# A change to a kernel

A Trainium2 kernel in raw Bass. Each change is traced through the code before it is run; then its result is given, and at the end why.

## The inputs

From the reference program:

~~~python
D_MODEL = 1024
BATCH = 1
SEQ = 128
DEPTH = 2
DEC_BATCH = 1
DEC_SEQ = 256
PAST_LEN = 128
GRID_W = 64
HEAD_DIM = 64
N_HEADS_NA = 8
WIN_ROWS = 8
WIN_COLS = 16
N_HEADS_SWA = 4
N_KV_SWA = 2
SWA_RADIUS = 128
SWA_BLOCK = 128
N_HEADS_RET = 4
RET_CHUNK = 128
CTX_Q_BLOCK = 128
WIDTH_NA = N_HEADS_NA * HEAD_DIM
WIDTH_SWA = N_HEADS_SWA * HEAD_DIM
WIDTH_KV_SWA = N_KV_SWA * HEAD_DIM
WIDTH_RET = N_HEADS_RET * HEAD_DIM
IN_SPLITS = (WIDTH_NA, WIDTH_NA, WIDTH_NA, WIDTH_SWA, WIDTH_KV_SWA, WIDTH_KV_SWA,
             WIDTH_RET, WIDTH_RET, WIDTH_RET, WIDTH_RET, D_MODEL, D_MODEL, D_MODEL)
IN_COLS = sum(IN_SPLITS)
N_GROUPS = 4
EXPERTS_PER_GROUP = 4
N_EXPERTS = N_GROUPS * EXPERTS_PER_GROUP
TOP_K_EXPERT = 2
D_EXPERT = D_MODEL // 4
ROPE_BASE = 10000.0
EPS = 1e-6
kernel_name = "hybrid_dit_natten_swa_retention_hmoe_step"
F32 = jnp.float32
~~~

The reference program's inputs, by name, type and shape:

~~~text
x_prompt: float32 [1, 128, 1024]
x_sample: float32 [1, 256, 1024]
c: float32 [1, 1024]
cache_na_k: float32 [1, 2, 8, 128, 64]
cache_na_v: float32 [1, 2, 8, 128, 64]
cache_swa_k: float32 [1, 2, 2, 128, 64]
cache_swa_v: float32 [1, 2, 2, 128, 64]
state_ret: float32 [1, 2, 2, 4, 64, 64]
c_ctx: float32 [1024]
ada_w: float32 [2, 1024, 6144]
ada_b: float32 [2, 6144]
norm1_g: float32 [2, 1024]
norm2_g: float32 [2, 1024]
w_in: float32 [2, 1024, 6144]
na_rpb: float32 [2, 8, 15, 31]
swa_sink: float32 [2, 4]
ret_decay: float32 [2, 2, 4]
ret_norm_g: float32 [2, 256]
w_br_na: float32 [2, 512, 1024]
w_br_swa: float32 [2, 256, 1024]
w_br_ret: float32 [2, 256, 1024]
w_out: float32 [2, 1024, 1024]
router_group_w: float32 [2, 1024, 4]
router_group_b: float32 [2, 4]
router_expert_w: float32 [2, 1024, 16]
router_expert_b: float32 [2, 16]
w_gate: float32 [2, 16, 1024, 256]
w_up: float32 [2, 16, 1024, 256]
w_down: float32 [2, 16, 256, 1024]
final_norm_g: float32 [1024]
~~~

## The kernel

This version passes the check below. Parts that the changes do not touch are left out, as marked.

~~~python
from contextlib import ExitStack
import numpy as np
import concourse.bass as bass
from concourse import mybir
F32 = mybir.dt.float32
U32 = mybir.dt.uint32
I32 = mybir.dt.int32
ALU = mybir.AluOpType
ACT = mybir.ActivationFunctionType
AX_X = mybir.AxisListType.X
P = 128
D = 1024
DEPTH = 2
TILES = 3
TOK = TILES * P
KT = D // P
GRID_W = 64
HD = 64
HEADS_NA, HEADS_SWA, KV_SWA, HEADS_RET = 8, 4, 2, 4
WIN_COLS, WIN_ROWS = 16, 8
RPB_W = 2 * WIN_COLS - 1
RPB = (2 * WIN_ROWS - 1) * RPB_W
GRID_ROWS = 256 // GRID_W
N_EXP, N_GRP, D_EXP = 16, 4, 256
IN_COLS = 6144
EPS = 1e-6
NEG = -1e30
EXTRA = 5
BLOCKS = N_EXP + EXTRA
QA, KA, VA, QS, KS, VS, QR, KR, VR, GR = 0, 512, 1024, 1536, 1792, 1920, 2048, 2304, 2560, 2816
Z_COLS = 3072
CH = 256
SLOTS = 4
Z_CHUNKS = Z_COLS // CH
G_CHUNKS = (IN_COLS - Z_COLS) // CH
LAYER_CHUNKS = 6 * 4 + Z_CHUNKS + G_CHUNKS + 4 + 4 + 2 * N_EXP + N_EXP
SLOT_LOADS = 16 * LAYER_CHUNKS // SLOTS
BIAS_W = P + 6 * GRID_W + P
C_IDENT, C_COS, C_SIN = 0, 128, 192
C_COLMASK = 256
C_SWAMASK = 320
C_POS = 1088
C_IOTA = 1092
C_TURN = 1108
C_BEFORE = 1236
C_ONE = 1364
C_BLOCK = 1365
C_IOTA5 = 1381
C_END = 1461
C_MASKF, C_MASKB, C_DIFFF, C_DIFFB = 1461, 1589, 1717, 1845
C_ALL = 1973
# ... lines 52 to 86 left out
def build(nc, a, out):
    ctx = ExitStack()
    with ctx:
        def sb(name, shape):
            return ctx.enter_context(nc.sbuf_tensor(name, shape, F32))
        def sem(name):
            return ctx.enter_context(nc.semaphore(name))
# ... lines 94 to 121 left out
        bias = biasT[:, :].rearrange("p (h c) -> p h c", c=BIAS_W)
        oT = biasT[:, 0:KT * TOK].rearrange("p (b n) -> p b n", n=TOK)
        gb = sb("gb", [P, 2, D])
        mrow = sb("mrow", [2, 2 * D])
        work = sb("work", [P, 15 * 256])
        sbuf_s = work[:, 0:3072].rearrange("p (g h c) -> p g h c", g=2, h=4)
        pT = work[:, 3072:3840].rearrange("p (b c) -> p b c", b=2)
# ... lines 129 to 138 left out
        cond = sb("cond", [P, KT, 2])
# ... lines 140 to 168 left out
        nmx = sb("nmx", [P, 2, 4])
        den = sb("den", [P, 2, 4])
        rden = sb("rden", [P, 2, 4])
        sk = sb("sk", [P, 2, 4])
# ... lines 173 to 175 left out
        slot_i = ctx.enter_context(nc.sbuf_tensor("slot_i", [P, 2, TILES], U32))
        extra_i = ctx.enter_context(nc.sbuf_tensor("extra_i", [1, 8], I32))
        fing = biasT[:, 0:D]
        ps = ctx.enter_context(nc.psum_tensor("ps", [P, 8, 512], F32))
        ident = cst[:, C_IDENT:C_IDENT + P]
        init_loaded = sem("init_loaded")
        INIT_LOADS = 7
        SMALL_L = 16 * 27
# ... lines 184 to 189 left out
        adab_loaded = sem("adab_loaded")
        ADA = 12
        ada_row = sem("ada_row")
        mod_psum, MODP = sem("mod_psum"), 2
        mod_ready, MODR = sem("mod_ready"), 4
        gb_psum, GB = sem("gb_psum"), 8
        gb_ready = sem("gb_ready")
        x_ready, XR = sem("x_ready"), 2
        ssq_ready, SSQ = sem("ssq_ready"), 6
        pool_step = sem("pool_step")
        POOL_L = 3
# ... lines 201 to 208 left out
        KV_L = 5 * 16
        rot_act = sem("rot_act")
        rot_dve = sem("rot_dve")
        RD = 6
# ... lines 213 to 217 left out
        BIAS_L = 2 + HEADS_NA
        s_psum, SU = sem("s_psum"), 36
        s_ready = sem("s_ready")
        nmax_ready, NG = sem("nmax_ready"), 9
        exp_ready = sem("exp_ready")
        sink_exp = sem("sink_exp")
        pt_psum = sem("pt_psum")
        pT_ready = sem("pT_ready")
        pv_done = sem("pv_done")
# ... lines 227 to 243 left out
        GT = 24
# ... lines 245 to 278 left out
        DVE_CHAIN = 132
# ... lines 280 to 283 left out
        GROUPS = [(t, kind) for t in range(TILES) for kind in range(3)]
        SCALED = (0, 1, 2, 3, 8, 9, 13, 14)
        POSITION = [0, 2, 1, 3]
        SEG = {}
        n = 0
        for name, count in (("ada0", 8), ("z", Z_CHUNKS), ("g", G_CHUNKS), ("ada2", 4), ("br", 4), ("out", 4),
                            ("ada3", 8), ("ada5", 4), ("moe", 3 * N_EXP)):
            SEG[name] = n
            n += count
        BR_EXTRA = 32
        SLOT_LAYER = SLOT_LOADS + BR_EXTRA
        def moe_seq(u):
            return 0 if u < 0 else 2 + 3 * u
        def moe_down_seq(u):
            return 3 * (u + 1) + 4
        def blocks(l, i, u):
            return l * N_EXP + i * 4 + (u + 1)
        passed = sem("passed")
        def wait_apart(eng, semaphore, value):
            eng.wait_ge(semaphore, value)
            eng.sem_inc(passed, 1)
        INTER = {1: (3, 0), 2: (4, 1)}
# ... lines 306 to 318 left out
            def put(slot, src, l, seq):
                sp.wait_ge(chunk_done, l * LAYER_CHUNKS + (seq + 1))
                sp.dma_start(ring[:, slot] if src.shape[1] == KT else
                             ring[:, slot].rearrange("p k c -> p (k c)").rearrange("p (j n) -> p j n", n=D),
                             src).then_inc(slot_loaded[slot], 16)
            with sp.Fori(0, DEPTH) as l:
                seq = [0]
                def columns(w, first, count, rows="(p k) c -> p k c"):
                    base = seq[0]
                    with sp.Fori(0, count // SLOTS) as i:
                        for s in range(SLOTS):
                            col = sp.snap(i * (SLOTS * CH) + (first + s * CH))
                            kw = {"k": KT} if rows.startswith("(p k)") else {"p": P}
                            src = w[bass.ds(l, 1)].rearrange("a r c -> (a r) c").rearrange(rows, **kw)[:, :, bass.ds(col, CH)]
                            put(s, src, l, i * SLOTS + (base + s))
                    seq[0] += count
# ... lines 335 to 348 left out
                def expert(name, e, slot, i, n):
                    w = a[name].rearrange("l e r c -> (l e) r c")[bass.ds(e, 1)]
                    w = w.rearrange("a (p j) c -> p (a j) c", j=2) if name == "w_down" else \
                        w.rearrange("a (p k) c -> p (a k) c", k=KT)
                    put(slot, w, l, i * 12 + (SEG["moe"] + n))
# ... lines 354 to 356 left out
                def step(i, u):
                    n = moe_seq(u)
                    e = sp.snap(l * N_EXP + i * 4 + (u + 1))
                    expert("w_gate", e, n % SLOTS, i, n)
                    expert("w_up", e, (n + 1) % SLOTS, i, n + 1)
                    before = sp.snap(l * N_EXP + i * 4 + u)
                    expert("w_down", before, (n + 2) % SLOTS, i, n + 2)
# ... lines 364 to 391 left out
        def _(pe):
            def loaded(seg, l, i, s, more=0):
                first = 16 * (SEG[seg] // SLOTS + 1 + more) + (BR_EXTRA if SEG[seg] >= SEG["br"] else 0)
                pe.wait_ge(slot_loaded[s], l * SLOT_LAYER + i * 16 + first)
            def columns_of_mod(l, section, which):
                pe.wait_ge(ada_row, l * ADA + 2 * section + 4 + 1)
                for sec in range(2):
                    for k in range(KT):
                        mm = pe.matmul(ps[:, 4, (sec * KT + k) * 2:(sec * KT + k) * 2 + 2],
                                       mrow[0:2, sec * D + k:(sec + 1) * D:KT], cst[0:2, C_IDENT:C_IDENT + 2],
                                       start=True, stop=True)
                mm.then_inc(mod_psum, 1)
            def broadcast_gate(l, section):
                pe.wait_ge(ada_row, l * ADA + 2 * section + 2 + 1)
                for cnd in range(2):
                    for half in range(2):
                        pe.matmul(ps[:, 4 + 2 * cnd + half, :], cst[0:2, C_IDENT + cnd:C_IDENT + cnd + 1].to_broadcast([2, P]),
                                  mrow[0:2, half * 512:(half + 1) * 512], start=True, stop=True).then_inc(gb_psum, 1)
            def norm_transposes(l, which):
                pe.wait_ge(mod_ready, l * MODR + 2 * which + 2)
                pe.wait_ge(xn_ready, l * XN + 3 * which + 3)
                for k in range(KT):
                    for t in range(TILES):
                        mm = pe.transpose(ps[:, k, t * P:(t + 1) * P], xn[:, t, k:D:KT], ident)
                    mm.then_inc(xT_psum, 1)
                pe.wait_ge(hT_dve, l * HT + 8 * which + 8)
                wait_apart(pe, hT_act, l * HT + 8 * which + 8)
            pe.wait_ge(init_loaded, 16 * INIT_LOADS)
            pe.wait_ge(init_dve, 3)
            with pe.Fori(0, DEPTH) as l:
                def ada_rows(seg, section, count, b0=0):
                    wait_apart(pe, ada_row, l * ADA + 2 * section + 1)
                    with pe.Fori(0, count) as i:
                        pe.wait_ge(ada_row, l * ADA + i * 2 + 2 * section + 1)
                        for s in range(SLOTS):
                            loaded(seg, l, i, s)
                            for k in range(KT):
                                mm = pe.matmul(ps[0:2, b0 + s // 2, (s % 2) * CH:(s % 2 + 1) * CH], cond[:, k, :],
                                               ring[:, s, k, :], start=(k == 0), stop=(k == KT - 1))
                            mm.then_inc(chunk_done, 1)
                pe.wait_ge(x_ready, l * XR + 1)
                ada_rows("ada0", 0, 2)
                columns_of_mod(l, 0, 0)
                norm_transposes(l, 0)
                with pe.Fori(0, Z_CHUNKS // SLOTS) as i:
                    for s in range(SLOTS):
                        loaded("z", l, i, s)
                        b = 3 * (s % 2)
                        if s % 2 == 0:
                            pe.wait_ge(zt_dve, l * ZD + i * 2 + s // 2 + 1)
# ... lines 442 to 482 left out
                def heads_of(g):
                    t, kind = GROUPS[g]
                    for j in range(4):
                        if kind < 2:
                            h = 4 * kind + j
                            hp, qb, kb, cb = HD * (h % 2), h // 2, 4 + h // 2, h // 2
                            v0, vc = VA + h * HD, h
                        else:
                            pos = POSITION[j]
                            hp, qb, kb, cb = HD * (pos % 2), 8 + pos // 2, 10, 4
                            v0, vc = VS + (j // 2) * HD, 8 + j // 2
                        yield t, j, hp, qb, kb, cb, v0, vc
# ... lines 495 to 507 left out
                def prob_transposes(g, j):
                    t = GROUPS[g][0]
                    u = 4 * g + j
                    pe.wait_ge(exp_ready, l * SU + (u + 1))
                    if u >= 2:
                        pe.wait_ge(pT_ready, l * SU + (u - 1))
                    for c in range(1 if t == 0 else 3):
                        mm = pe.transpose(ps[:, 4 + u % 2, c * P:(c + 1) * P], sbuf_s[:, g % 2, j, c * P:(c + 1) * P], ident)
                    mm.then_inc(pt_psum, 1)
# ... lines 517 to 532 left out
                for g in range(NG):
# ... lines 534 to 536 left out
                    for j in range(4):
                        if j < 3:
                            prob_transposes(g, j + 1)
                        values(g, j)
                pe.wait_ge(o_ready, l * NG + NG)
                pe.wait_ge(kd_ready, l * 4 + 4)
                for i, t in enumerate((0, 0, 1, 2)):
# ... lines 544 to 584 left out
                            pe.wait_ge(gate_ready, l * GT + i * 8 + (b + 1))
                            for k in range(KT):
                                mm = pe.matmul(ps[:, b, 0:TOK], ring[:, s, k, j * P:(j + 1) * P], hT[:, k, :],
                                               start=(k == 0), stop=(k == KT - 1))
                            mm.then_inc(gate_psum if j == 0 else chunk_done, 1)
                pe.wait_ge(gate_ready, l * GT + GT + 8)
                ada_rows("ada2", 2, 1)
                broadcast_gate(l, 2)
                for j in range(KT):
                    s = j // 2
                    b = 3 * (j % 2)
                    if j % 2 == 0:
                        first = 16 * (SEG["br"] // SLOTS) + 48
# ... lines 598 to 613 left out
                    for t in range(TILES):
                        for k in range(KT):
                            mm = pe.matmul(ps[:, 3 * (s % 2) + t, 0:CH], zT[:, k, t * P:(t + 1) * P], ring[:, s, k, :],
                                           start=(k == 0), stop=(k == KT - 1))
                    mm.then_inc(chunk_done, 1)
                pe.wait_ge(out_read, l * 4 + 4)
                ada_rows("ada3", 3, 2)
                columns_of_mod(l, 3, 1)
                norm_transposes(l, 1)
                for t in range(TILES):
                    for k in range(KT):
                        mm = pe.matmul(ps[:, 0, t * 20:(t + 1) * 20], hT[:, k, t * P:(t + 1) * P], rw[:, k, :],
                                       start=(k == 0), stop=(k == KT - 1))
                mm.then_inc(lo_psum, 1)
                for t in range(TILES):
# ... lines 629 to 636 left out
                    pe.matmul(ps[:, 0, 64 + 16 * t:80 + 16 * t], cst[:, C_BEFORE:C_BEFORE + P], hotsum[:, t, :],
                              start=(t == 0), stop=True)
                for t in range(TILES):
                    mm = pe.matmul(ps[:, 0, 112:128], ones, hotsum[:, t, :], start=(t == 0), stop=(t == TILES - 1))
                mm.then_inc(rank_psum, 1)
                pe.wait_ge(h2_ready, l * TILES + TILES)
                ada_rows("ada5", 5, 1, 2)
                broadcast_gate(l, 5)
                def inputs_turned(i, u):
                    buf = (u + 1) % 4
                    pe.wait_ge(xg_loaded[buf], l * 64 + i * 16 + 16 * ((u + 1) // 4 + 1))
                    if u >= 0:
                        pe.wait_ge(hg_act, blocks(l, i, u))
                        pe.wait_ge(hg_dve, blocks(l, i, u))
                    for k in range(KT):
                        mm = pe.transpose(ps[:, k // 4, (k % 4) * P:(k % 4 + 1) * P], xg[:, buf, k * P:(k + 1) * P], ident)
                    mm.then_inc(xgT_psum, 1)
# ... lines 654 to 666 left out
                def activations_turned(i, u):
                    pe.wait_ge(a_made, blocks(l, i, u) + 2)
                    for j in range(2):
                        mm = pe.transpose(ps[:, 4, j * P:(j + 1) * P], act_a[:, (u + 1) % 2, j:CH:2], ident)
                    mm.then_inc(aT_psum, 1)
                def down(i, u, last=False):
                    pe.wait_ge(aTs_ready, blocks(l, i, u) + 1)
                    pe.wait_ge(y_act, blocks(l, i, u) + 1)
                    pe.wait_ge(y_dve, blocks(l, i, u) + 1)
                    n = 11 if last else moe_down_seq(u)
                    loaded("moe", l, i * 3, n % SLOTS, n // SLOTS)
                    w = ring[:, n % SLOTS].rearrange("p k c -> p (k c)").rearrange("p (j n) -> p j n", n=D)
                    for half in range(2):
                        for j in range(2):
                            mm = pe.matmul(ps[:, 5 + half, :], aTs[:, (u + 1) % 2, j, :], w[:, j, half * 512:(half + 1) * 512],
                                           start=(j == 0), stop=(j == 1))
                        mm.then_inc(y_psum if half == 0 else chunk_done, 1)
                pe.wait_ge(ada_row, l * ADA + ADA + 1)
                pe.wait_ge(gb_ready, l * GB + GB)
                inputs_turned(0, -1)
# ... lines 687 to 735 left out
        def _(dve):
            count = [0]
            def link(ins):
                count[0] += 1
                ins.then_inc(dve_chain, 1)
            def linked(l):
                dve.wait_ge(dve_chain, l * DVE_CHAIN + count[0])
            def bcast(ap, shape, axis):
                return ap.unsqueeze(axis).to_broadcast(shape)
# ... lines 745 to 752 left out
            dve.wait_ge(init_dve, 2)
            dve.tensor_scalar(cond[:, :, :], cond[:, :, :], 0.5, None, ALU.mult).then_inc(init_dve, 1)
            dve.wait_ge(act_init, 3)
            dve.scalar_tensor_tensor(out=lg[:, :], in0=lgt[:, 0, :], scalar=0.0, in1=lgt[:, 3, :],
# ... lines 757 to 774 left out
            dve.tensor_tensor(decv, decv, back, ALU.add).then_inc(init_dve, 1)
            dve.wait_ge(init_dve, 14)
            with dve.Fori(0, DEPTH) as l:
                def done(seg, n):
                    dve.wait_ge(chunk_done, l * LAYER_CHUNKS + (SEG[seg] + SLOTS) + n)
                def ada_rows(seg, which, count, b0=0):
                    wait_apart(dve, adab_loaded, l * 64 + 16 * (which + 1))
                    with dve.Fori(0, count) as i:
                        for b in range(2):
                            done(seg, i * SLOTS + 2 * (b + 1))
                            row = mrow[0:2, bass.ds(i * D + b * 512, 512)]
                            dve.tensor_tensor(row, row, ps[0:2, b0 + b, :], ALU.add).then_inc(ada_row, 1)
                def modulation_columns(which):
                    dve.wait_ge(mod_psum, l * MODP + which + 1)
                    dve.wait_ge(gains_loaded, l * 32 + 32)
                    v = ps[:, 4, 0:32].rearrange("p (s k c) -> p s k c", s=2, c=2)
                    dve.tensor_copy(shift[:, :, :], v[:, 0]).then_inc(mod_ready, 1)
                    dve.scalar_tensor_tensor(out=scale[:, :, :], in0=v[:, 1], scalar=1.0,
                                             in1=bcast(gain[:, which, :], [P, KT, 2], 2),
                                             op0=ALU.add, op1=ALU.mult).then_inc(mod_ready, 1)
                def norm(which):
                    dve.wait_ge(rstd_ready, l * RS + which + 1)
                    for t in range(TILES):
                        dve.tensor_scalar(xn[:, t, :], x[:, t, :], rstd[:, t:t + 1], None, ALU.mult).then_inc(xn_ready, 1)
                    dve.wait_ge(mod_ready, l * MODR + 2 * which + 2)
                    for k in range(0, KT, 2):
                        dve.wait_ge(xT_psum, l * XT + 8 * which + k + 1)
                        for c, (n0, n1) in enumerate(((0, P), (P, TOK))):
                            dve.tensor_scalar(hT[:, k, n0:n1], ps[:, k, n0:n1], scale[:, k, c:c + 1], shift[:, k, c:c + 1],
                                              ALU.mult, ALU.add).then_inc(hT_dve, 1)
                ada_rows("ada0", 0, 2)
                modulation_columns(0)
                norm(0)
                with dve.Fori(0, Z_CHUNKS // SLOTS) as i:
                    for s in (0, 2):
                        done("z", i * SLOTS + (s + 1))
                        dve.tensor_copy(zt[:, :, bass.ds(i * (SLOTS * CH) + s * CH, CH)],
                                        ps[:, 0:3, 0:CH]).then_inc(zt_dve, 1)
                for h in range(HEADS_NA):
                    dve.wait_ge(bias_psum, l * HEADS_NA + h + 1)
# ... lines 815 to 843 left out
                def maxima(g):
                    t, kind = GROUPS[g]
                    if g >= 2:
                        dve.wait_ge(pt_psum, l * SU + 4 * (g - 1))
                    for j in range(4):
                        wait_apart(dve, s_psum, l * SU + 4 * g + j + 1)
                        w = P if t == 0 else 384
                        h = 4 * kind + j if kind < 2 else 0
# ... lines 852 to 855 left out
                        dve.tensor_tensor_reduce(sbuf_s[:, g % 2, j, 0:w], ps[:, (4 * g + j) % 4, 0:w], add, 1.0, NEG,
                                                 ALU.add, ALU.max, mx[:, g % 2, j:j + 1]).then_inc(s_ready, 1)
                    dve.wait_ge(s_ready, l * SU + 4 * g + 4)
                    if kind == 2:
                        link(dve.tensor_tensor(mx[:, g % 2, :], mx[:, g % 2, :], sink[:, :], ALU.max))
                        linked(l)
                        link(dve.tensor_scalar(nmx[:, g % 2, :], mx[:, g % 2, :], -1.0, None, ALU.mult))
                        linked(l)
                        dve.tensor_tensor(sk[:, g % 2, :], sink[:, :], nmx[:, g % 2, :], ALU.add).then_inc(nmax_ready, 1)
                    else:
                        dve.tensor_scalar(nmx[:, g % 2, :], mx[:, g % 2, :], -1.0, None, ALU.mult).then_inc(nmax_ready, 1)
# ... lines 867 to 885 left out
                def diagonal(bank, i, par):
                    v = ps[par * HD:(par + 1) * HD, bank, :].rearrange("p (i b e) -> p i b e", i=2, b=2)
                    return v[:, i, :, par * HD:(par + 1) * HD]
# ... lines 889 to 902 left out
                def by_parity(ap, n):
                    return ap.rearrange("p (b r n) -> p r b n", b=2, n=n)
# ... lines 905 to 914 left out
                def head_view(ap):
                    return ap.rearrange("p (h d) -> p h d", d=HD)
# ... lines 917 to 976 left out
                for s in range(4):
# ... lines 978 to 985 left out
                    dve.wait_ge(out_read, l * 4 + s + 1)
                    ins = dve.tensor_tensor(x[:, :, cols], x[:, :, cols], tmp, ALU.add)
                    if s < 3:
                        link(ins)
                    else:
                        ins.then_inc(x_ready, 1)
                ada_rows("ada3", 2, 2)
                modulation_columns(1)
                linked(l)
                dve.wait_ge(x_ready, l * XR + 1 + 1)
                norm(1)
                iota16 = cst[:, C_IOTA:C_IOTA + 16]
                iota4 = cst[:, C_IOTA:C_IOTA + 4]
                def one_hot(values, n, iota, maximum, tmp, idx, out_hot):
                    link(dve.tensor_reduce(maximum, values, AX_X, ALU.max))
                    linked(l)
                    link(dve.tensor_tensor(tmp, values, bcast(maximum, [P, TILES, n], 2), ALU.is_equal))
                    linked(l)
                    link(dve.scalar_tensor_tensor(out=tmp, in0=tmp, scalar=-99.0, in1=bcast(iota, [P, TILES, n], 1),
                                                  op0=ALU.mult, op1=ALU.add))
                    linked(l)
                    link(dve.tensor_reduce(idx, tmp, AX_X, ALU.min))
                    linked(l)
                    link(dve.tensor_tensor(out_hot, tmp, bcast(idx, [P, TILES, n], 2), ALU.is_equal))
                    linked(l)
# ... lines 1011 to 1090 left out
                def inputs_copied(i, u):
                    dve.wait_ge(xgT_psum, blocks(l, i, u) + 1)
                    dve.tensor_copy(hgT[:, (u + 1) % 2, 4:8, :].rearrange("p k n -> p (k n)"), ps[:, 1, :]).then_inc(hg_dve, 1)
                def activated(i, u):
                    par = (u + 1) % 2
                    dve.wait_ge(th_ready, blocks(l, i, u) + 1)
                    dve.scalar_tensor_tensor(out=act_t[:, par], in0=act_t[:, par], scalar=1.0, in1=ps[:, 2 + par, 0:CH],
                                             op0=ALU.add, op1=ALU.mult).then_inc(e_mul, 1)
                    dve.wait_ge(e_mul, blocks(l, i, u) + 1)
                    done("moe", i * 12 + moe_seq(u) + 2)
                    dve.tensor_tensor(act_a[:, par], act_t[:, par], ps[:, 2 + par, CH:2 * CH], ALU.mult).then_inc(a_made, 1)
                def activations_copied(i, u):
                    dve.wait_ge(aT_psum, blocks(l, i, u) + 1)
                    dve.tensor_copy(aTs[:, (u + 1) % 2].rearrange("p j n -> p (j n)"), ps[:, 4, 0:CH]).then_inc(aTs_ready, 1)
                def output_copied(i, u, last=False):
                    buf = (u + 1) % 4
                    done("moe", i * 12 + (11 if last else moe_down_seq(u)) + 1)
                    dve.wait_ge(y_free, blocks(l, i, u) + 1)
                    dve.tensor_copy(yb[:, buf, 512:D], ps[:, 6, :]).then_inc(y_dve, 1)
                inputs_copied(0, -1)
                activated(0, -1)
                inputs_copied(0, 0)
                with dve.Fori(0, 3) as i:
                    for u in range(4):
                        activated(i, u)
                        activations_copied(i, u - 1)
                        inputs_copied(i, u + 1)
                        output_copied(i, u - 1)
                for u in range(3):
                    activated(3, u)
                    activations_copied(3, u - 1)
                    if u < 2:
                        inputs_copied(3, u + 1)
                    output_copied(3, u - 1)
                activations_copied(3, 2)
                output_copied(3, 2, last=True)
                wait_apart(dve, routed, l + 1)
                extra = dve.value_load(extra_i[0:1, 0:1], min_val=0, max_val=EXTRA)
                with dve.If(extra > 0):
                    wait_apart(dve, y_free, l * N_EXP + N_EXP + 4)
                    with dve.Fori(0, EXTRA) as n:
# ... lines 1132 to 1136 left out
                        dve.wait_ge(ov_m, l * EXTRA + n + 1)
                        dve.tensor_tensor(act_a[:, 0], act_t[:, 0], ps[:, 2, CH:2 * CH], ALU.mult).then_inc(ov_a, 1)
                        dve.wait_ge(ov_aT, l * EXTRA + n + 1)
                        dve.tensor_copy(aTs[:, 0].rearrange("p j n -> p (j n)"), ps[:, 4, 0:CH]).then_inc(ov_as, 1)
                        dve.wait_ge(ov_y, l * EXTRA + n + 1)
                        dve.tensor_copy(yb[:, 0].rearrange("p (h c) -> p h c", h=2), ps[:, 5:7, :]).then_inc(ov_ye, 1)
# ... lines 1143 to 1147 left out
                for t in range(TILES):
# ... lines 1149 to 1158 left out
                    else:
                        ins.then_inc(x_ready, 1)
                linked(l)
                dve.wait_ge(x_ready, l * XR + XR + 1)
                assert count[0] == DVE_CHAIN, count[0]
            dve.wait_ge(rstd_ready, DEPTH * RS + 1)
# ... lines 1165 to 1169 left out
        def _(act):
            act.wait_ge(init_loaded, 16 * INIT_LOADS)
            act.activation(condt[:, :, :], condr[:, :, :], ACT.Tanh, scale=0.5).then_inc(act_init, 1)
            act.wait_ge(init_dve, 1)
            act.activation(lgt[:, 2, :], lgt[:, 1, :], ACT.Exp, scale=-1.0).then_inc(act_init, 1)
            act.wait_ge(act_init, 2)
            act.activation(lgt[:, 3, :], lgt[:, 2, :], ACT.Ln, bias=1.0).then_inc(act_init, 1)
            act.wait_ge(init_dve, 10)
            act.activation(qdec[:, :, :, :], qdec[:, :, :, :], ACT.Exp).then_inc(act_init, 1)
            act.activation(kdec[:, :, :, :], kdec[:, :, :, :], ACT.Exp).then_inc(act_init, 1)
            act.activation(cdec[:, :, :, :], cdl[:, :, :, :], ACT.Exp).then_inc(act_init, 1)
# ... lines 1181 to 1188 left out
            def squares(ready):
                act.wait_ge(*ready)
                for t in range(TILES):
                    act.activation(xn[:, t, :], x[:, t, :], ACT.Square, accum_out=ssq[:, t:t + 1]).then_inc(ssq_ready, 1)
            with act.Fori(0, DEPTH) as l:
                def done(seg, n):
                    act.wait_ge(chunk_done, l * LAYER_CHUNKS + (SEG[seg] + SLOTS) + n)
# ... lines 1196 to 1215 left out
                for rp in range(2):
                    for h in range(HEADS_NA):
# ... lines 1218 to 1220 left out
                        act.dma_start(bias_turned[rp * GRID_W:(rp + 1) * GRID_W, h, :].rearrange("p (s c) -> p s c", s=6),
                                      src).then_inc(small_loaded, 16)
                def norm(which):
                    act.wait_ge(mod_ready, l * MODR + 2 * which + 2)
                    for k in range(1, KT, 2):
                        act.wait_ge(xT_psum, l * XT + 8 * which + k + 1)
                        for c, (n0, n1) in enumerate(((0, P), (P, TOK))):
                            act.activation(hT[:, k, n0:n1], ps[:, k, n0:n1], ACT.Identity, scale=scale[:, k, c:c + 1],
                                           bias=shift[:, k, c:c + 1]).then_inc(hT_act, 1)
                def gate_rows(which, factor):
                    for n in range(4):
                        act.wait_ge(gb_psum, l * GB + 4 * which + n + 1 + 1)
                        act.activation(gb[:, n // 2, (n % 2) * 512:(n % 2 + 1) * 512], ps[:, 4 + n, :], ACT.Copy,
                                       scale=factor).then_inc(gb_ready, 1)
                squares((x_ready, l * XR + 1))
                norm(0)
                with act.Fori(0, Z_CHUNKS // SLOTS) as i:
                    for s in (1, 3):
                        done("z", i * SLOTS + (s + 1))
                        act.activation(zt[:, :, bass.ds(i * (SLOTS * CH) + s * CH, CH)], ps[:, 3:6, 0:CH],
                                       ACT.Copy).then_inc(zt_act, 1)
                act.wait_ge(bias_psum, l * HEADS_NA + HEADS_NA)
                act.wait_ge(zt_dve, l * ZD + ZD + 1)
                act.wait_ge(zt_act, l * ZD + ZD + 1)
                act.activation(rot[:, 0, 0:256].rearrange("p (ha hb i) -> p hb ha i", ha=2, hb=2),
                               zt[:, 0, QS:QS + 256].rearrange("p (hb ha i) -> p hb ha i", ha=2, hb=2), ACT.Copy).then_inc(rot_act, 1)
                act.activation(rot[:, 0, 256:384], zt[:, 0, KS:KS + P], ACT.Copy).then_inc(rot_act, 1)
                for u in range(1, TP, 2):
                    act.wait_ge(t_psum, l * TP + u + 1)
                    if u == 9:
                        act.activation(kcT[:, 4, :], ps[:, 1, 0:P], ACT.Copy).then_inc(t_act, 1)
                        continue
                    v = u if u < 8 else u - 2
                    act.activation(qkT[:, v, :], ps[:, u % 8, 0:TOK], ACT.Copy,
                                   scale=HD ** -0.5 if v in SCALED else 1.0).then_inc(t_act, 1)
                act.activation(tgr, zt[:, :, GR:GR + 256], ACT.Tanh, scale=0.5).then_inc(tgr_ready, 1)
                def exps(g):
                    t, kind = GROUPS[g]
                    w = P if t == 0 else 384
                    act.wait_ge(nmax_ready, l * NG + g + 1)
                    for j in range(4):
                        act.activation(sbuf_s[:, g % 2, j, 0:w], sbuf_s[:, g % 2, j, 0:w], ACT.Exp,
                                       bias=nmx[:, g % 2, j:j + 1], accum_out=den[:, g % 2, j:j + 1]).then_inc(exp_ready, 1)
                    if kind == 2:
                        act.activation(sk[:, g % 2, :], sk[:, g % 2, :], ACT.Exp).then_inc(sink_exp, 1)
                def copies(g):
                    t = GROUPS[g][0]
                    w = P if t == 0 else 384
                    for j in range(4):
                        u = 4 * g + j
                        act.wait_ge(pt_psum, l * SU + u + 1)
                        if u >= 2:
                            act.wait_ge(pv_done, l * SU + u - 1)
                        act.activation(pT[:, u % 2, 0:w], ps[:, 4 + u % 2, 0:w], ACT.Copy).then_inc(pT_ready, 1)
                exps(0)
                for g in range(NG):
                    if g + 1 < NG:
                        exps(g + 1)
                    copies(g)
                for j in range(1, KT, 2):
                    act.wait_ge(ot_psum, l * KT + j + 1)
                    act.activation(oT[:, j, :], ps[:, j, 0:TOK], ACT.Copy).then_inc(ot_act, 1)
                with act.Fori(0, G_CHUNKS // SLOTS) as i:
                    for b in range(8):
                        if b % 2 == 0:
# ... lines 1286 to 1293 left out
                for t in range(TILES):
                    act.wait_ge(h2_psum, l * TILES + t + 1)
                    act.activation(xn[:, t, :].rearrange("p (h c) -> p h c", h=2), ps[:, 2 + 2 * t:4 + 2 * t, :],
                                   ACT.Copy).then_inc(h2_ready, 1)
                act.wait_ge(router_sub, l * 2 + 1)
                act.activation(r4[:, 2], r4[:, 2], ACT.Exp).then_inc(router_exp, 1)
                act.wait_ge(router_sub, l * 2 + 2)
                act.activation(r1[:, 4, :], r1[:, 4, :], ACT.Exp).then_inc(router_exp, 1)
                gate_rows(1, 1.0)
                def inputs_copied(i, u):
                    act.wait_ge(xgT_psum, blocks(l, i, u) + 1)
                    act.activation(hgT[:, (u + 1) % 2, 0:4, :].rearrange("p k n -> p (k n)"), ps[:, 0, :],
                                   ACT.Copy).then_inc(hg_act, 1)
                def gate_tanh(i, u):
                    par = (u + 1) % 2
                    if u >= 0:
                        act.wait_ge(a_made, blocks(l, i, u))
                    done("moe", i * 12 + moe_seq(u) + 2)
                    act.activation(act_t[:, par], ps[:, 2 + par, 0:CH], ACT.Tanh, scale=0.5).then_inc(th_ready, 1)
                def output_copied(i, u):
                    buf = (u + 1) % 4
                    act.wait_ge(y_psum, blocks(l, i, u) + 1)
                    act.wait_ge(y_free, blocks(l, i, u) + 1)
                    act.activation(yb[:, buf, 0:512], ps[:, 5, :], ACT.Copy).then_inc(y_act, 1)
                inputs_copied(0, -1)
                gate_tanh(0, -1)
# ... lines 1320 to 1353 left out
            def root(n, ready, src, mid, dst, width, mean, signal):
                wait_apart(pool, *ready)
                pool.tensor_scalar(mid[:, :], src[:, :], 1.0 / mean, EPS, ALU.mult, ALU.add).then_inc(pool_step, 1)
                pool.wait_ge(pool_step, n)
                pool.tensor_tensor(dst[:, :], mid[:, :], mhalf[:, 0:width], ALU.pow).then_inc(signal, 1)
# ... lines 1359 to 1362 left out
                def ada_bias(first, count, ready):
                    pool.wait_ge(*ready)
                    pool.dma_start(mrow[0:2, 0:count], a["ada_b"][bass.ds(l, 1), first:first + count].to_broadcast([2, count])
                                   ).then_inc(adab_loaded, 16)
# ... lines 1367 to 1402 left out
                def load_block(row, buf):
                    pool.dma_start(xg[:, buf, :], a["xs"][bass.ds(row, P)]).then_inc(xg_loaded[buf], 16)
                def store_block(i, u):
                    buf = (u + 1) % 4
                    row = pool.snap(i * (4 * P) + (u + 1) * P)
                    pool.wait_ge(y_act, blocks(l, i, u) + 2)
                    pool.wait_ge(y_dve, blocks(l, i, u) + 2)
                    pool.dma_start(a["ys"][bass.ds(row, P)], yb[:, buf, :]).then_inc(y_stored, 16)
# ... lines 1411 to 1440 left out
_OUTS = {"y_prompt": (1, 128, 1024), "y_sample": (1, 256, 1024), "new_na_k": (1, 2, 8, 128, 64),
         "new_na_v": (1, 2, 8, 128, 64), "new_swa_k": (1, 2, 2, 128, 64), "new_swa_v": (1, 2, 2, 128, 64),
         "new_state": (1, 2, 2, 4, 64, 64)}
def kernel(**inputs):
# ... lines 1445 to 1452 left out
    for name, v in laid.items():
        arrays[f"in_{name}"] = v
        args[name] = nc.dram_tensor(f"in_{name}", v.shape, mybir.dt.from_np(v.dtype), kind="ExternalInput").ap()
    for name, shape in _OUTS.items():
        outs[name] = nc.dram_tensor(f"out_{name}", shape, F32, kind="ExternalOutput").ap()
    for name in ("xs", "ys"):
        args[name] = nc.dram_tensor(f"scratch_{name}", (BLOCKS * P, D), F32, kind="Internal").ap()
# ... lines 1460 to 1463 left out
~~~

## The check

Each version is built for the chip and then run in the instruction-level simulator with its race detector on. The run must end, and the outputs must be finite and agree with the reference within bounds. A version can fail by a data race, a semaphore race, a deadlock, NaN or inf, wrong values, a read of memory that it has not written, or a refusal by the build. The simulator fills memory that was never written with NaN and refuses most reads of bytes that still belong to an earlier tile.

## Change 1, to the kernel above

~~~diff
--- before.py
+++ after.py
@@ -397,7 +397,7 @@
                 pe.wait_ge(ada_row, l * ADA + 2 * section + 4 + 1)
                 for sec in range(2):
                     for k in range(KT):
-                        mm = pe.matmul(ps[:, 4, (sec * KT + k) * 2:(sec * KT + k) * 2 + 2],
+                        mm = pe.matmul(ps[:, 7, (sec * KT + k) * 2:(sec * KT + k) * 2 + 2],
                                        mrow[0:2, sec * D + k:(sec + 1) * D:KT], cst[0:2, C_IDENT:C_IDENT + 2],
                                        start=True, stop=True)
                 mm.then_inc(mod_psum, 1)
@@ -407,10 +407,13 @@
                     for half in range(2):
                         pe.matmul(ps[:, 4 + 2 * cnd + half, :], cst[0:2, C_IDENT + cnd:C_IDENT + cnd + 1].to_broadcast([2, P]),
                                   mrow[0:2, half * 512:(half + 1) * 512], start=True, stop=True).then_inc(gb_psum, 1)
-            def norm_transposes(l, which):
-                pe.wait_ge(mod_ready, l * MODR + 2 * which + 2)
+            def norm_transposes(l, section, which):
                 pe.wait_ge(xn_ready, l * XN + 3 * which + 3)
+                pe.wait_ge(ada_row, l * ADA + 2 * section + 4 + 1)
                 for k in range(KT):
+                    if k == KT - 1:
+                        columns_of_mod(l, section, which)
+                        pe.wait_ge(mod_ready, l * MODR + 2 * which + 2)
                     for t in range(TILES):
                         mm = pe.transpose(ps[:, k, t * P:(t + 1) * P], xn[:, t, k:D:KT], ident)
                     mm.then_inc(xT_psum, 1)
@@ -419,20 +422,16 @@
             pe.wait_ge(init_loaded, 16 * INIT_LOADS)
             pe.wait_ge(init_dve, 3)
             with pe.Fori(0, DEPTH) as l:
-                def ada_rows(seg, section, count, b0=0):
-                    wait_apart(pe, ada_row, l * ADA + 2 * section + 1)
-                    with pe.Fori(0, count) as i:
-                        pe.wait_ge(ada_row, l * ADA + i * 2 + 2 * section + 1)
+                def ada_rows(seg, count, b0=0):
+                    for i in range(count):
                         for s in range(SLOTS):
                             loaded(seg, l, i, s)
                             for k in range(KT):
-                                mm = pe.matmul(ps[0:2, b0 + s // 2, (s % 2) * CH:(s % 2 + 1) * CH], cond[:, k, :],
+                                mm = pe.matmul(ps[0:2, b0 + 2 * i + s // 2, (s % 2) * CH:(s % 2 + 1) * CH], cond[:, k, :],
                                                ring[:, s, k, :], start=(k == 0), stop=(k == KT - 1))
                             mm.then_inc(chunk_done, 1)
-                pe.wait_ge(x_ready, l * XR + 1)
-                ada_rows("ada0", 0, 2)
-                columns_of_mod(l, 0, 0)
-                norm_transposes(l, 0)
+                ada_rows("ada0", 2)
+                norm_transposes(l, 0, 0)
                 with pe.Fori(0, Z_CHUNKS // SLOTS) as i:
                     for s in range(SLOTS):
                         loaded("z", l, i, s)
@@ -588,7 +587,7 @@
                                                start=(k == 0), stop=(k == KT - 1))
                             mm.then_inc(gate_psum if j == 0 else chunk_done, 1)
                 pe.wait_ge(gate_ready, l * GT + GT + 8)
-                ada_rows("ada2", 2, 1)
+                ada_rows("ada2", 1)
                 broadcast_gate(l, 2)
                 for j in range(KT):
                     s = j // 2
@@ -617,9 +616,8 @@
                                            start=(k == 0), stop=(k == KT - 1))
                     mm.then_inc(chunk_done, 1)
                 pe.wait_ge(out_read, l * 4 + 4)
-                ada_rows("ada3", 3, 2)
-                columns_of_mod(l, 3, 1)
-                norm_transposes(l, 1)
+                ada_rows("ada3", 2)
+                norm_transposes(l, 3, 1)
                 for t in range(TILES):
                     for k in range(KT):
                         mm = pe.matmul(ps[:, 0, t * 20:(t + 1) * 20], hT[:, k, t * P:(t + 1) * P], rw[:, k, :],
@@ -640,7 +638,7 @@
                     mm = pe.matmul(ps[:, 0, 112:128], ones, hotsum[:, t, :], start=(t == 0), stop=(t == TILES - 1))
                 mm.then_inc(rank_psum, 1)
                 pe.wait_ge(h2_ready, l * TILES + TILES)
-                ada_rows("ada5", 5, 1, 2)
+                ada_rows("ada5", 1, 2)
                 broadcast_gate(l, 5)
                 def inputs_turned(i, u):
                     buf = (u + 1) % 4
@@ -778,16 +776,15 @@
                 def done(seg, n):
                     dve.wait_ge(chunk_done, l * LAYER_CHUNKS + (SEG[seg] + SLOTS) + n)
                 def ada_rows(seg, which, count, b0=0):
-                    wait_apart(dve, adab_loaded, l * 64 + 16 * (which + 1))
-                    with dve.Fori(0, count) as i:
-                        for b in range(2):
-                            done(seg, i * SLOTS + 2 * (b + 1))
-                            row = mrow[0:2, bass.ds(i * D + b * 512, 512)]
-                            dve.tensor_tensor(row, row, ps[0:2, b0 + b, :], ALU.add).then_inc(ada_row, 1)
+                    dve.wait_ge(adab_loaded, l * 64 + 16 * (which + 1))
+                    for n in range(2 * count):
+                        done(seg, 2 * (n + 1))
+                        row = mrow[0:2, n * 512:(n + 1) * 512]
+                        dve.tensor_tensor(row, row, ps[0:2, b0 + n, :], ALU.add).then_inc(ada_row, 1)
                 def modulation_columns(which):
                     dve.wait_ge(mod_psum, l * MODP + which + 1)
                     dve.wait_ge(gains_loaded, l * 32 + 32)
-                    v = ps[:, 4, 0:32].rearrange("p (s k c) -> p s k c", s=2, c=2)
+                    v = ps[:, 7, 0:32].rearrange("p (s k c) -> p s k c", s=2, c=2)
                     dve.tensor_copy(shift[:, :, :], v[:, 0]).then_inc(mod_ready, 1)
                     dve.scalar_tensor_tensor(out=scale[:, :, :], in0=v[:, 1], scalar=1.0,
                                              in1=bcast(gain[:, which, :], [P, KT, 2], 2),
@@ -1112,13 +1109,13 @@
                 inputs_copied(0, 0)
                 with dve.Fori(0, 3) as i:
                     for u in range(4):
+                        activations_copied(i, u - 1)
                         activated(i, u)
-                        activations_copied(i, u - 1)
                         inputs_copied(i, u + 1)
                         output_copied(i, u - 1)
                 for u in range(3):
+                    activations_copied(3, u - 1)
                     activated(3, u)
-                    activations_copied(3, u - 1)
                     if u < 2:
                         inputs_copied(3, u + 1)
                     output_copied(3, u - 1)
@@ -1254,29 +1251,32 @@
                     act.activation(qkT[:, v, :], ps[:, u % 8, 0:TOK], ACT.Copy,
                                    scale=HD ** -0.5 if v in SCALED else 1.0).then_inc(t_act, 1)
                 act.activation(tgr, zt[:, :, GR:GR + 256], ACT.Tanh, scale=0.5).then_inc(tgr_ready, 1)
-                def exps(g):
+                def exp(g, j):
                     t, kind = GROUPS[g]
                     w = P if t == 0 else 384
-                    act.wait_ge(nmax_ready, l * NG + g + 1)
+                    if j == 0:
+                        act.wait_ge(nmax_ready, l * NG + g + 1)
+                    act.activation(sbuf_s[:, g % 2, j, 0:w], sbuf_s[:, g % 2, j, 0:w], ACT.Exp,
+                                   bias=nmx[:, g % 2, j:j + 1], accum_out=den[:, g % 2, j:j + 1]).then_inc(exp_ready, 1)
+                    if kind == 2 and j == 3:
+                        act.activation(sk[:, g % 2, :], sk[:, g % 2, :], ACT.Exp).then_inc(sink_exp, 1)
+                def copy(g, j):
+                    w = P if GROUPS[g][0] == 0 else 384
+                    u = 4 * g + j
+                    act.wait_ge(pt_psum, l * SU + u + 1)
+                    if u >= 2:
+                        act.wait_ge(pv_done, l * SU + u - 1)
+                    act.activation(pT[:, u % 2, 0:w], ps[:, 4 + u % 2, 0:w], ACT.Copy).then_inc(pT_ready, 1)
+                for j in range(4):
+                    exp(0, j)
+                for g in range(NG):
+                    copy(g, 0)
+                    copy(g, 1)
                     for j in range(4):
-                        act.activation(sbuf_s[:, g % 2, j, 0:w], sbuf_s[:, g % 2, j, 0:w], ACT.Exp,
-                                       bias=nmx[:, g % 2, j:j + 1], accum_out=den[:, g % 2, j:j + 1]).then_inc(exp_ready, 1)
-                    if kind == 2:
-                        act.activation(sk[:, g % 2, :], sk[:, g % 2, :], ACT.Exp).then_inc(sink_exp, 1)
-                def copies(g):
-                    t = GROUPS[g][0]
-                    w = P if t == 0 else 384
-                    for j in range(4):
-                        u = 4 * g + j
-                        act.wait_ge(pt_psum, l * SU + u + 1)
-                        if u >= 2:
-                            act.wait_ge(pv_done, l * SU + u - 1)
-                        act.activation(pT[:, u % 2, 0:w], ps[:, 4 + u % 2, 0:w], ACT.Copy).then_inc(pT_ready, 1)
-                exps(0)
-                for g in range(NG):
-                    if g + 1 < NG:
-                        exps(g + 1)
-                    copies(g)
+                        if g + 1 < NG:
+                            exp(g + 1, j)
+                        if j < 2:
+                            copy(g, j + 2)
                 for j in range(1, KT, 2):
                     act.wait_ge(ot_psum, l * KT + j + 1)
                     act.activation(oT[:, j, :], ps[:, j, 0:TOK], ACT.Copy).then_inc(ot_act, 1)
~~~

### Trace

1. Hunks in order.
- `columns_of_mod`: its output moves from PSUM bank 4 to bank 7.
- `norm_transposes`: gains `section`. It now waits on `xn_ready` and `ada_row` first, and calls `columns_of_mod` plus the `mod_ready` wait inside the k loop at k = 7.
- PE `ada_rows`: unrolled, with banks `b0 + 2 * i + s // 2`. The `ada_row` waits and the `x_ready` wait at the layer top are gone, and so are the separate `columns_of_mod(l, 0, 0)` and `columns_of_mod(l, 3, 1)` calls.
- PE call sites of ada2, ada3 and ada5: new argument lists.
- DVE `ada_rows`: unrolled, static `mrow` slices, bank `b0 + n`, and a plain `wait_ge` on `adab_loaded`.
- DVE `modulation_columns`: reads bank 7.
- DVE expert loops: `activations_copied(i, u - 1)` goes before `activated(i, u)`.
- ACT attention: `exps` and `copies` become `exp(g, j)` and `copy(g, j)`, interleaved.

2. Banks of the new `ada_rows`, ada0, count 2. i = 0: s = 0, 1 write bank 0 and s = 2, 3 write bank 1. i = 1: banks 2 and 3. DVE n = 0..3 reads banks 0..3 after `done(seg, 2 * (n + 1))`, that is `chunk_done` at 4 + 2, 4 + 4, 4 + 6, 4 + 8 for l = 0. PE bumps `chunk_done` once per chunk, so bank n is complete when it is read, and PE does not return to that bank inside the loop. The dropped per-trip `ada_row` wait guarded reuse of banks 0 and 1, which no longer occurs. For ada5, b0 = 2 and count = 1 give banks 2 and 3 on both sides. The `mrow` slices run 0..2047 in steps of 512, inside `2 * D`.

3. Does `ada_row` still reach what PE wants? For layer 0, section 0, PE waits for `0 * ADA + 0 + 4 + 1` = 5. DVE adds four, and the surrounding formulas all carry one initial count. That initial increment is not printed, but the same threshold guarded `columns_of_mod` in the passing kernel. Four increments are still made, so this wait is met.

4. The new PE order in `norm_transposes(l, 0, 0)`, layer 0:
`pe.wait_ge(xn_ready, l * XN + 3 * which + 3)` waits for 3. Only then comes the k loop, and only at k = 7 comes `columns_of_mod`, whose last matmul carries `mm.then_inc(mod_psum, 1)`. So on PE, `mod_psum` comes after `xn_ready >= 3`.

5. Who raises `xn_ready`? The printed producer is DVE `norm(which)`: `dve.tensor_scalar(xn[:, t, :], ...).then_inc(xn_ready, 1)` for t = 0, 1, 2. What stands before it on the DVE queue? The calls are `ada_rows("ada0", 0, 2)`, `modulation_columns(0)`, `norm(0)`, and no hunk touches those three lines or the body of `norm`. The hunk headers agree: the DVE hunk at 778 shrinks by one line to give an offset of -3, and the next hunk is 1112 to 1109, the same offset, so nothing between them moved.

6. What does `modulation_columns(0)` need? Its first line is `dve.wait_ge(mod_psum, l * MODP + which + 1)`, which is 1 for l = 0. The only printed increment of `mod_psum` is in `columns_of_mod`, now called only from inside `norm_transposes`. The removed line `columns_of_mod(l, 0, 0)` was the one that ran before the `xn_ready` wait.

7. Following both queues: DVE finishes `ada_rows` and stops at `mod_psum >= 1`. PE finishes `ada_rows` and stops at `xn_ready >= 3`. PE cannot reach `columns_of_mod` without the three `xn` products, and DVE cannot issue those before it passes the `mod_psum` wait. VectorE's queue is strict FIFO per the Trainium skill's TensorE page, and a wait sits in the DVE program itself, so `norm(0)` cannot overtake. Could an unseen initial increment satisfy one of the waits? An extra count of 3 on `xn_ready` would have made the old wait pass before `xn` was written. One extra on `mod_psum` would have let `modulation_columns(0)` read the columns before they existed. Both waits have exact counts that match the printed increments (three per norm, one per call), so the cycle stands.

8. Could ACT break the cycle? It runs `squares` and then waits in `norm` on `mod_ready >= 2`, which is produced by DVE `modulation_columns`. It is a third waiter and raises neither `xn_ready` nor `mod_psum`. `squares` writes `xn` as scratch but increments `ssq_ready`. The cycle is closed.

9. Does anything fail earlier? In layer 0, before the stop, PE writes banks 0..3 and DVE reads them in the order of step 2. `mrow` is written by the Pool DMA, and DVE waits on `adab_loaded` for 16 before it adds. With the `x_ready` wait gone, PE only starts the ada matmuls sooner; their inputs are `cond` (guarded by `init_dve` 3) and the ring (guarded by `loaded`). The plain waits that replace `wait_apart` drop only increments of `passed`; no printed line waits on `passed`. No race shows here.

10. Bank 7 itself: the columns use bank 7 while transposes k = 0..6 use banks 0..6, and k = 7 waits for `mod_ready` 2, after DVE has read both halves. That part is consistent but is never reached.

11. Remaining places, briefly. `activations_copied(i, u - 1)` needs `aT_psum` for block u - 1, whose `a_made` came from the preceding `activated(i, u - 1)`. Whether PE queues gate_up of u first lies in left-out lines, but DVE does not block it through that swap in any printed line. In ACT, `exp(g + 1, j)` follows `copy(g, 1)`, and `copy(g, 2)` needs `pv_done` at 4g + 1, which follows `values(g, 0)`. `scores`, `values` and part of `maxima` are left out, so no finding is made. Both lie after the stop.

12. Weighing: the wait cycle between PE (`xn_ready`) and DVE (`mod_psum`) is met in the first layer, on every schedule, ahead of all the later changed code. The forecast is a run that stops with PE, DVE and ACT waiting on each other.

Verdict before the run: it deadlocks (chance of passing: 3 in 100).

### Result

The version deadlocked.

~~~text
DeadlockException: Deadlock detected!
simulate(): machine quiescent with 5 timeline(s) still parked — deadlock:
  Core 0: DVE waits for PE, PE waits for DVE.
  The program has branches, so an instruction said to be still to come may never run.
  Core 0: DVE is stuck at I-5676 (FusedRegOps, just before kernel.py:788): mod_psum (Sem112) is 0 and must be >= 1. PE I-961 (Matmult, kernel.py:400) would add 1, but comes 37 instructions after I-5650, where PE is stuck; 1 more instruction would add to it.
  Core 0: PE is stuck at I-5650 (FusedRegOps, just before kernel.py:418): xn_ready (Sem120) is 0 and must be >= 3. DVE I-2911 (TensorScalarPtr, kernel.py:795) would add 1, but comes 3 instructions after I-5676, where DVE is stuck; 5 more instructions would add to it.
  Core 0: SP is stuck at I-5569 (FusedRegOps, just before kernel.py:321): chunk_done (Sem107) is 12 and must be >= 13. PE I-848 (Matmult, kernel.py:430) adds 1 on each pass of its loop, and PE is stuck in that loop at I-5650; 63 more instructions would add to it.
  Core 0: ACT is stuck at I-4424 (RegisterAlu, just before kernel.py:1225): mod_ready (Sem113) is 0 and must be >= 2. DVE I-2908 (TensorCopy, kernel.py:788) would add 1, but comes 1 instruction after I-5676, where DVE is stuck; 3 more instructions would add to it.
  Core 0: PL is stuck at I-5783 (FusedRegOps, just before kernel.py:1365): mod_psum (Sem112) is 0 and must be >= 1. PE I-961 (Matmult, kernel.py:400) would add 1, but comes 37 instructions after I-5650, where PE is stuck; 1 more instruction would add to it.
~~~

## Trying a fix

Step 7 found this cycle: the message's DVE `mod_psum` 0 of 1 at line 788 and PE `xn_ready` 0 of 3 at line 418. DVE must make the `xn` products before `modulation_columns`; moving PE's columns forward would undo the change. Norm 1 has the same slip.

~~~diff
--- before.py
+++ after.py
@@ -794,4 +794,5 @@
                     for t in range(TILES):
                         dve.tensor_scalar(xn[:, t, :], x[:, t, :], rstd[:, t:t + 1], None, ALU.mult).then_inc(xn_ready, 1)
+                    modulation_columns(which)
                     dve.wait_ge(mod_ready, l * MODR + 2 * which + 2)
                     for k in range(0, KT, 2):
@@ -801,5 +802,4 @@
                                               ALU.mult, ALU.add).then_inc(hT_dve, 1)
                 ada_rows("ada0", 0, 2)
-                modulation_columns(0)
                 norm(0)
                 with dve.Fori(0, Z_CHUNKS // SLOTS) as i:
@@ -988,5 +988,4 @@
                         ins.then_inc(x_ready, 1)
                 ada_rows("ada3", 2, 2)
-                modulation_columns(1)
                 linked(l)
                 dve.wait_ge(x_ready, l * XR + 1 + 1)
~~~

DVE now raises `xn_ready` to 3 before it waits for `mod_psum`, so PE can turn seven blocks, make the columns and release `modulation_columns`. Counts stay the same, and norm 1 keeps its `linked` and `x_ready` waits. The main risk is Pool: `rstd_ready` must come before its wait for `mod_psum`, and that order is left out. The changed attention and expert orders are also untested. A pass is likelier than not. Chance of passing: 76 in 100.

The patched version passed the check.

The pass bears out the cycle. It also shows that neither norm's `rstd_ready` stood behind a wait for that same norm's `mod_psum` count, though the lines that raise it are left out. The patched version was not run on a chip. The patch cures the fault at both norms and gives up no hunk. The attention and expert hunks were not tested alone. The try's "would undo the change" is false: moving PE's columns forward would take back only the new order in `norm_transposes`.

## Why change 1 failed

The rule comes from the code: two in-order engines stop for good when each waits for a count that the other raises only after its own wait. Before the change, `columns_of_mod` ran before `norm_transposes` in both halves of a layer, so its increment never stood behind the `xn_ready` wait of its own norm. The Trainium skill's page on debugging hangs lists an unsatisfiable set of semaphore waits as a cause, so a chip would hang too (not run).

The trace in hindsight. The forecast was right, and by the real cause. Steps 4 to 7 decided it.

One phrase in step 12 is false: "PE, DVE and ACT waiting on each other". The cycle has two members, PE and DVE. ACT waits for `mod_ready` >= 2, but it raises neither semaphore of the cycle, as step 8 itself said. The trace also did not follow Pool, stuck at `mod_psum` >= 1, or SP, stuck at `chunk_done` >= 13.

The result settles step 7's doubt about unseen initial counts, since both semaphores are 0. Step 3 assumed an unprinted initial increment of `ada_row`. Step 11 left the attention order open because `scores`, `values` and part of `maxima` are left out. The patched version passed with the attention and expert orders of the change in place, so they stopped nothing in that run.

To carry over. When a call that raises a semaphore moves behind another wait on one engine, check the partner engine's order: what raises the semaphore of the new wait must not stand behind a wait that needs the moved increment.
